# A change to a kernel

A Trainium2 kernel in Tile. Each change is traced through the code before it is run; then its result is given, and at the end why.

## The inputs

From the reference program:

~~~python
D_MODEL = 2048
BATCH = 1
SEQ = 256
DEPTH = 1
N_MEM = 256
MIX_W = D_MODEL // 2
GLA_HEADS = 4
GLA_DV = MIX_W // GLA_HEADS
GLA_DK = GLA_DV // 2
GLA_RANK = 16
GLA_TAU = 16.0
GLA_CHUNK = 64
SB_HEADS = 8
SB_DH = MIX_W // SB_HEADS
SB_BLOCK = 128
MEM_HEADS = 4
MEM_DH = MIX_W // MEM_HEADS
N_BRANCH = 3
D_FF = int(math.ceil(8 * D_MODEL / 3 / 256) * 256)
EPS = 1e-6
SPLIT_SIZES = [
    GLA_HEADS * GLA_DK,
    GLA_HEADS * GLA_DK,
    GLA_HEADS * GLA_DV,
    GLA_HEADS * GLA_DV,
    GLA_RANK,
    SB_HEADS * SB_DH,
    SB_HEADS * SB_DH,
    SB_HEADS * SB_DH,
    MEM_HEADS * MEM_DH,
    N_BRANCH * D_MODEL,
]
IN_W = int(sum(SPLIT_SIZES))
SPLIT_POINTS = [int(p) for p in np.cumsum(SPLIT_SIZES)[:-1]]
kernel_name = "hybrid_gla_stickbreaking_memxattn_gated"
_drawn_inputs = setup_inputs
def setup_inputs(seed: int = 0) -> dict:
    key = jax.random.key(seed)
    ks = jax.random.split(key, 24)
    L, D = DEPTH, D_MODEL
    def w(k, shape, fan_in):
        return jax.random.normal(k, shape, jnp.float32) * (fan_in ** -0.5)
    def gain(k, shape):
        return 1.0 + 0.02 * jax.random.normal(k, shape, jnp.float32)
    return {
        "x": jax.random.normal(ks[0], (BATCH, SEQ, D), jnp.float32),
        "mem": jax.random.normal(ks[1], (BATCH, N_MEM, D), jnp.float32),
        "attn_norm": gain(ks[2], (L, D)),
        "w_in": w(ks[3], (L, D, IN_W), D),
        "gla_w_a2": w(ks[4], (L, GLA_RANK, GLA_HEADS * GLA_DK), GLA_RANK),
        "gla_b_a": 0.1 * jax.random.normal(ks[5], (L, GLA_HEADS * GLA_DK), jnp.float32),
        "gla_out_norm": gain(ks[6], (L, GLA_DV)),
        "w_br_gla": w(ks[7], (L, GLA_HEADS * GLA_DV, D), GLA_HEADS * GLA_DV),
        "sb_q_norm": gain(ks[8], (L, SB_DH)),
        "sb_k_norm": gain(ks[9], (L, SB_DH)),
        "w_br_sb": w(ks[10], (L, SB_HEADS * SB_DH, D), SB_HEADS * SB_DH),
        "mem_norm": gain(ks[11], (L, D)),
        "w_mem_kv": w(ks[12], (L, D, 2 * MEM_HEADS * MEM_DH), D),
        "mem_q_norm": gain(ks[13], (L, MEM_DH)),
        "mem_k_norm": gain(ks[14], (L, MEM_DH)),
        "w_br_mem": w(ks[15], (L, MEM_HEADS * MEM_DH, D), MEM_HEADS * MEM_DH),
        "w_o": w(ks[16], (L, D, D), D),
        "ffn_norm": gain(ks[17], (L, D)),
        "w_gate_up": w(ks[18], (L, D, 2 * D_FF), D),
        "w_down": w(ks[19], (L, D_FF, D), D_FF),
    }
def setup_inputs(seed=0):
    import zlib
    import numpy as np
    out = dict(_drawn_inputs(seed))
    spreads = {}
    factors = {'attn_norm': 3.408,
     'gla_b_a': 4.056,
     'gla_out_norm': 8.0,
     'sb_q_norm': 29.378,
     'sb_k_norm': 25.3,
     'mem_norm': 8.0,
     'mem_q_norm': 8.0,
     'mem_k_norm': 8.0,
     'ffn_norm': 12.112}
    for name, (base, spread) in spreads.items():
        noise = np.random.default_rng([zlib.crc32(name.encode()), seed]).standard_normal(out[name].shape)
        drawn = base * np.exp(spread * noise) if base else spread * noise
        out[name] = __import__('jax').numpy.asarray(drawn.astype(out[name].dtype))
    for name, factor in factors.items():
        out[name] = (out[name] * factor).astype(out[name].dtype)
    return out
~~~

## The kernel

This version passes the check below.

~~~python
from contextlib import ExitStack
import numpy as np
import concourse.bass as bass
import concourse.tile as tile
from concourse import mybir
from concourse._compat import with_exitstack
F32 = mybir.dt.float32
F32R = mybir.dt.float32r
I32 = mybir.dt.int32
AF = mybir.ActivationFunctionType
ALU = mybir.AluOpType
AX = mybir.AxisListType
P = 128
T = 256
D = 2048
KD = D // P
NB = 512
KG = 4
MIX = 1024
GH, GDK, GDV, GR, GC = 4, 128, 256, 16, 64
SH, SD = 8, 128
MH, MD = 4, 256
FF = 5632
EPS = 1e-6
TAU = 16.0
SP = KG
PAD = 96
A_GA = 3072
O_GQ, O_GK, O_GV, O_GR, O_SQ = 0, 512, 1024, 2048, 3072
O_SK, O_SV, O_MQ, O_G = O_SQ + MIX, O_SQ + 2 * MIX, O_SQ + 3 * MIX, O_SQ + 4 * MIX
VECS = {
    "mem_norm": 16,
    "attn_norm": 16,
    "ffn_norm": 16,
    "mem_k_norm": 2,
    "mem_q_norm": 2,
    "gla_out_norm": 2,
    "sb_q_norm": 1,
    "sb_k_norm": 1,
}
C_ID, C_STRICT, C_CAUSAL = 0, P, 2 * P
C_R = 3 * P
R_LATER, R_ONES, R_TRI, R_REST, R_IND = (P * i for i in range(5))
R_W = R_IND + 2
C_W = C_R + R_W
def constants():
    i, j = np.arange(P)[:, None], np.arange(P)[None, :]
    same = (i // GC) == (j // GC)
    blocks = [
        i == j,
        i < j,
        i <= j,
        i > j,
        np.ones((P, P), bool),
        (i <= j) & same,
        i > j,
        (i // GC) == np.arange(P // GC)[None, :],
    ]
    scale = [1, 1, 1, 1, 1, 1 / TAU, 1 / TAU, 1 / TAU]
    return np.concatenate([b.astype(np.float32) * np.float32(s) for b, s in zip(blocks, scale)], 1)
@with_exitstack
def trunk(ctx: ExitStack, tc: tile.TileContext, a, out):
    nc = tc.nc
    PS = bass.MemoryType.PSUM
    dve, act, pe = nc.vector, nc.scalar, nc.tensor
    const = ctx.enter_context(tc.tile_pool(name="const", bufs=1))
    IT = 2 * NB
    dram = ctx.enter_context(tc.tile_pool(name="dram", bufs=1, space=bass.MemoryType.DRAM))
    free_raw, splits, turn = [], [], [0]
    def widen(name, raw, w, side="right"):
        pool = tc.alloc_tile_pool(name=name, bufs=1, side=side, reuse_waits="tile")
        free_raw.extend([(pool, raw, "raw")] * raw)
        splits.extend([(pool, w)] * w)
        return pool
    def give_up(pool):
        for x in (free_raw, splits):
            x[:] = [y for y in x if y[0] is not pool]
    def narrow(pool):
        give_up(pool)
        pool.release()
    pad = tc.alloc_tile_pool(name="pad", bufs=1, side="right")
    pad.tile([P, PAD], F32, name="pad")
    ring1 = widen("ring1", 3, 4)
    gog = tc.alloc_tile_pool(name="gog", bufs=2, side="right")
    small = ctx.enter_context(tc.tile_pool(name="small", bufs=2))
    main = ctx.enter_context(tc.tile_pool(name="main", bufs=1))
    xpool = ctx.enter_context(tc.tile_pool(name="xpool", bufs=1))
    fpool = ctx.enter_context(tc.tile_pool(name="fpool", bufs=1))
    ps = ctx.enter_context(tc.tile_pool(name="ps", bufs=4, space=PS))
    def acc():
        return ps.tile([P, NB], F32, tag="acc", name="acc", bufs=4)
    def tmp():
        return ps.tile([P, NB], F32, tag="tmp", name="tmp", bufs=4)
    background, making = [], set()
    def step():
        while background:
            try:
                return next(background[0])
            except StopIteration:
                background.pop(0)
    def flush():
        while background:
            step()
    def pipelined(stages, n, gap, pause=False):
        for r in range(n + gap * (len(stages) - 1)):
            for i in reversed(range(len(stages))):
                j = r - gap * i
                if 0 <= j < n:
                    stages[i](j)
                    yield
            if pause:
                yield
    def split(hi, lo, src, scale=None):
        if scale is None:
            act.copy(hi, src)
            dve.tensor_tensor(lo, src, hi.bitcast(F32), op=ALU.subtract)
        else:
            act.activation(hi, src, AF.Copy, scale=scale)
            dve.scalar_tensor_tensor(lo, src, scale, hi.bitcast(F32), op0=ALU.mult, op1=ALU.subtract)
    def rsqrt_mean(ss, n, width):
        m = small.tile([P, width], F32, name="rs_m", bufs=4)
        dve.tensor_scalar(m[:], ss, 1.0 / n, EPS, op0=ALU.mult, op1=ALU.add)
        h = small.tile([P, width], I32, name="rs_h", bufs=4)
        dve.tensor_scalar(h[:], m[:].bitcast(I32), 1, None, op0=ALU.logical_shift_right)
        yi = small.tile([P, width], I32, name="rs_i", bufs=4)
        dve.tensor_scalar(yi[:], h[:], float(0x5F3759DF), -1.0, op0=ALU.subtract, op1=ALU.mult)
        y = yi[:].bitcast(F32)
        for k in range(4):
            t = small.tile([P, width], F32, name="rs_t", bufs=4)
            dve.scalar_tensor_tensor(t[:], y, -0.5, y, op0=ALU.mult, op1=ALU.mult)
            dve.tensor_tensor(t[:], t[:], m[:], op=ALU.mult)
            yn = small.tile([P, width], F32, name=f"rs_y{k}", bufs=4)
            dve.scalar_tensor_tensor(yn[:], t[:], 1.5, y, op0=ALU.add, op1=ALU.mult)
            y = yn[:]
        return y
    def loads():
        slot = pool, bufs, tag = free_raw.pop(0)
        return pool.tile([P, KG, NB], F32, tag=tag, name="raw", bufs=bufs), lambda: free_raw.append(slot)
    def parts():
        turn[0] += 1
        pool, n = splits[turn[0] % len(splits)]
        return [pool.tile([P, IT], F32R, tag=f"w{x}", name=f"w{x}", bufs=n) for x in "hl"]
    kit, halves = None, []
    def piece():
        if kit is not None:
            return kit.tile([P, NB], F32, tag="cv", name="cv", bufs=8)
        if not halves:
            two = gog.tile([P, 2, NB], F32, name="two", tag="g_og")
            halves.extend([two[:, 1], two[:, 0]])
        return halves.pop()
    def gemm(xs, w, c0, row0=0, first=(), load=nc.sync.dma_start, fine=False):
        o = [acc() for _ in range(2)]
        nk = len(xs)
        sizes = list(first)
        sizes += [min(KG, nk - k) for k in range(sum(sizes), nk, KG)]
        k0 = 0
        for n in sizes:
            xp = [x() if callable(x) else x for x in xs[k0 : k0 + n]]
            raw, done = loads()
            r0 = row0 + k0
            load(raw[:, :n], w[c0 // NB, :, r0 : r0 + n])
            for g in range(0, n, 2):
                m = min(2, n - g)
                wh, wl = (x[:].rearrange("p (k n) -> p k n", k=2) for x in parts())
                split(wh[:, :m], wl[:, :m], raw[:, g : g + m])
                if g + m == n:
                    done()
                for t in range(2):
                    s = slice(t * P, (t + 1) * P)
                    for j in range(m):
                        xh, xl = xp[g + j]
                        k = k0 + g + j
                        pe.matmul(o[t][:], xh[:, s], wh[:, j], start=k == 0, stop=False)
                        pe.matmul(o[t][:], xh[:, s], wl[:, j], start=False, stop=False)
                        pe.matmul(o[t][:], xl[:, s], wh[:, j], start=False, stop=k == nk - 1)
                    if fine and t == 0:
                        step()
                step()
            k0 += n
        return o
    def sgemm(xs, forms, w, blks, p, row0=0, late=False, moved=True, base=None, end=False):
        nk = len(xs)
        o = {(t, j): acc() for t in range(2) for j in range(2)}
        x0, x1 = tmp(), tmp()
        c, q, loaded, begun = {}, {}, {}, set()
        def load(j, k):
            raw, done = loads()
            n = min(KG, nk - k)
            nc.sync.dma_start(raw[:, :n], w[blks[j], :, row0 + k : row0 + k + n])
            return raw, done
        def mm(dst, xp, wh, wl, last):
            xh, xl = xp
            pe.matmul(dst[:], xh, wh, start=id(dst) not in begun, stop=False, skip_group_check=True)
            begun.add(id(dst))
            pe.matmul(dst[:], xh, wl, start=False, stop=False, skip_group_check=True)
            pe.matmul(dst[:], xl, wh, start=False, stop=last, skip_group_check=True)
        def half(raw, g):
            wh, wl = (x[:].rearrange("p (k n) -> p k n", k=2) for x in parts())
            split(wh, wl, raw[:, g : g + 2])
            return wh, wl
        def prod(dst, left, b, last, *sums):
            for g in range(0, p, 2):
                for to, of in sums:
                    x, y = (q[i][0][:, g : g + 2] for i in (to, of))
                    dve.tensor_tensor(x, x, y, op=ALU.add)
                wh, wl = half(q[b][0], g)
                for i in range(2):
                    mm(dst, left[g + i], wh[:, i], wl[:, i], last and g + i == p - 1)
                step()
        def single(h, t):
            return [[x[:, t * P : (t + 1) * P] for x in xs[h * SP + i]] for i in range(SP)]
        def formed(f):
            return [[x[:, f, i] for x in forms] for i in range(SP)]
        def made():
            while id(forms) in making:
                step()
        def put(at, *src):
            if base and at[0]:
                v = base(at[1])
                dve.tensor_tensor(v, v, src[0][:], op=ALU.add)
                if len(src) > 1:
                    dve.tensor_tensor(v, v, src[1][:], op=ALU.subtract)
                return
            if late or at[0]:
                c[at] = piece()
                dst = c[at][:]
            else:
                dst = o[at][:]
                begun.add(id(o[at]))
            if len(src) == 1:
                act.copy(dst, src[0][:])
            else:
                dve.tensor_tensor(dst, src[0][:], src[1][:], op=ALU.subtract)
        def fetch(i, j, k):
            q[i] = load(j, k)
            loaded.update({(j, k + g): (q[i][0], g, None) for g in range(p, SP, 2)})
        def p1():
            fetch(21, 0, SP)
            prod(x0, single(1, 0), 21, False)
            put((0, 0), x0)
        def p2(last):
            fetch(11, 0, 0)
            prod(o[0, 0], single(0, 0), 11, last)
            if moved and not late:
                nc.gpsimd.dma_start(q[11][0][:, :p], q[21][0][:, :p], accum_op=ALU.add)
        def p3(last):
            if 12 not in q:
                fetch(12, 1, 0)
            prod(o[0, 1], formed(0), 12, last)
        def q4(last):
            prod(o[1, 0], single(0, 1), 11, last, *([] if moved and not late else [(11, 21)]))
        def p5():
            fetch(22, 1, SP)
            prod(x1, formed(1), 21, True, (21, 22))
            c["p5"] = piece()
            act.copy(c["p5"][:], x1[:])
        def p6():
            if 12 not in q:
                fetch(12, 1, 0)
            nc.gpsimd.dma_start(q[22][0][:, :p], q[12][0][:, :p], accum_op=ALU.add)
            prod(x0, formed(2), 21, False, (21, 12))
            put((0, 1), c["p5"], x0)
        def p7():
            prod(x0, formed(3), 22, True)
            put((1, 0), x0)
            put((1, 1), c["p5"], x0)
        def rest(j, k, last):
            if (j, k) not in loaded:
                raw, done = load(j, k)
                loaded.update({(j, k + g): (raw, g, done if g or k + 2 == nk else None) for g in (0, 2)})
            raw, g, done = loaded[j, k]
            wh, wl = half(raw, g)
            if done:
                done()
            for t in range(2):
                for i in range(2):
                    xp = [x[:, t * P : (t + 1) * P] for x in xs[k + i]]
                    mm(o[t, j], xp, wh[:, i], wl[:, i], (t, j) in last and i == 1)
            step()
        r0, r1 = ([(rest, j, k) for k in range(2 * SP, nk, 2)] for j in range(2))
        l21, l22, l11, l12 = (
            [(rest, j, k + g) for g in range(p, SP, 2)] for j, k in ((0, SP), (1, SP), (0, 0), (1, 0))
        )
        a, b, e, f, g, h, i = ((x,) for x in (p1, p2, p3, q4, p5, p6, p7))
        if late:
            seq = [a, *l21, b, *l11, *r0, *r1[:1], (made,), g, *l22, *r1[1:2], h, e, *l12, *r1[2:3], i, f, *r1[3:]]
        elif end:
            seq = [a, *l21, *r0, g, h, *l22, b, *l11, e, *l12, i, f, *r1]
        else:
            seq = [a, *l21, *r0[:2], g, *r0[2:], h, *l22, b, *l11, e, *l12, *r1[:2], i, *r1[2:3], f, *r1[3:]]
        uses = {21: [a, g, h, f, *l21], 22: [g, h, i, *l22], 11: [b, f, *l11], 12: [h, e, *l12]}
        into = {p2: [(0, 0)], p3: [(0, 1)], q4: [(1, 0)]}
        todo = [into.get(x[0], [(t, x[1]) for t in range(2)] if len(x) > 1 else []) for x in seq]
        gone = []
        for n, (what, *args) in enumerate(seq):
            left = {at for later in todo[n + 1 :] for at in later}
            last = [at for at in todo[n] if at not in left]
            what(*args, *([last] if args else [bool(last)] if what in into else []))
            for x, by in uses.items():
                if (what, *args) in by and not any(y in by for y in seq[n + 1 :]):
                    q[x][1]()
            for j in range(2):
                if j not in gone and (p7,) not in seq[n + 1 :] and not {(0, j), (1, j)} & left:
                    gone.append(j)
                    def result(t, j=j):
                        if (t, j) in c:
                            dve.tensor_tensor(c[t, j][:], o[t, j][:], c[t, j][:], op=ALU.add)
                            return c[t, j][:]
                        return o[t, j][:]
                    yield j, result
    def form_tiles():
        return [fpool.tile([P, 4, SP, P], F32R, name=f"s{x}", tag=f"s{x}") for x in "hl"]
    def make_forms(parts, place):
        def add(dst, a, b, op=ALU.add):
            dve.tensor_tensor(dst, a, b, op=op)
        def make():
            a = {}
            for k in range(2):
                for i in range(2):
                    at = piece()
                    a[i, k] = at[:].rearrange("p (k t) -> p k t", k=SP)
                    n = 0
                    for h, l in parts:
                        m = h.shape[1]
                        lo, hi = max(k * SP, n), min((k + 1) * SP, n + m)
                        if lo < hi:
                            add(
                                a[i, k][:, lo - k * SP : hi - k * SP],
                                *(x[:, lo - n : hi - n, i * P : (i + 1) * P].bitcast(F32) for x in (h, l)),
                            )
                        n += m
                    yield
            a11, a12, a21, a22 = a[0, 0], a[0, 1], a[1, 0], a[1, 1]
            for f, dst, x, y, op in (
                (1, a21, a22, a21, ALU.subtract),
                (3, a22, a12, a22, ALU.subtract),
                (2, a12, a21, a12, ALU.subtract),
                (0, a11, a11, a12, ALU.add),
            ):
                add(dst, x, y, op)
                yield
                split(place[0][:, f], place[1][:, f], dst)
                yield
            making.remove(id(place))
        making.add(id(place))
        background.append(make())
        return place
    def transpose(dst, src):
        pe.transpose(dst, src, ident)
    def load_T(tiles, src, gain, stage):
        have, at = set(), []
        for h, l in tiles:
            at += [(h[:, k], l[:, k]) for k in range(h.shape[1])]
        def chunk(k):
            if k not in have:
                g, G = (k, 1) if k < 2 else (k // 2 * 2, 2)
                have.update(range(g, g + G))
                r = stage.tile([P, 2, T], F32, name="xraw", tag="xraw", bufs=6)
                (nc.scalar if g == 0 and src is a["memT"] else nc.sync).dma_start(
                    r[:, :G], src[g * P : (g + G) * P, :].rearrange("(g p) t -> p g t", p=P)
                )
                if g == 0 and src is a["memT"]:
                    first()
                for j in range(G):
                    split(*at[g + j], r[:, j], gain[:, g + j : g + j + 1])
            return at[k]
        return [lambda k=k: chunk(k) for k in range(KD)]
    def token_rstd(name, src, r, n):
        ss = const.tile([P, 2], F32, name=f"{name}_ss")
        for t in range(2):
            raw, done = loads()
            x = raw[:].rearrange("p g n -> p (g n)")
            nc.sync.dma_start(x, src[t * P : (t + 1) * P, :])
            act.activation(x, x, AF.Square, accum_out=ss[:, t : t + 1])
            done()
            yield
        y = rsqrt_mean(ss[:], D, 2)
        dve.tensor_copy(r[:], y)
        dve.tensor_scalar(n[:], y, -1.0, None, op0=ALU.mult)
    def evac(dst, o, rstd):
        for t in range(2):
            act.activation(dst[:, t], o[t][:], AF.Copy, scale=rstd[:, t : t + 1])
    def project(dst, xs, w, c0, rstd):
        for n in range(0, MIX, NB):
            evac(dst[:, :, n : n + NB], gemm(xs, w, c0 + n), rstd)
    def normed_T(dst, src, heads, dim, gain, scratch, wait=0):
        for _ in range(wait):
            yield
        ss = small.tile([P, 2, heads], F32, name="hn_ss")
        for t in range(2):
            for n in range(0, MIX, NB):
                sq = scratch()
                act.activation(sq[:], src[:, t, n : n + NB], AF.Square)
                dve.tensor_reduce(
                    ss[:, t, n // dim : (n + NB) // dim],
                    sq[:].rearrange("p (h d) -> p h d", d=dim),
                    axis=AX.X,
                    op=ALU.add,
                )
            yield
        y = rsqrt_mean(ss[:].rearrange("p t h -> p (t h)"), dim, 2 * heads)
        for t in range(2):
            v = src[:, t].rearrange("p (h d) -> p h d", h=heads)
            dve.tensor_tensor(
                v, v, y[:, t * heads : (t + 1) * heads].unsqueeze(2).to_broadcast([P, heads, dim]), op=ALU.mult
            )
            yield
        yield
        e = dim // P
        for c in range(0, 8, 2 * e):
            for q in range(e):
                p = tmp()
                for i in range(2):
                    ch = c + q + i * e
                    for t in range(2):
                        transpose(p[:, i * T + t * P : i * T + (t + 1) * P], src[:, t, ch * P : (ch + 1) * P])
                d = dst[:, c + q : c + q + e + 1 : e, :]
                act.activation(d, p[:].rearrange("p (c t) -> p c t", c=2), AF.Copy, scale=gain[:, q : q + 1])
                yield
    w_in, w_kv = a["w_in"], a["w_mem_kv"]
    vecs = const.tile([P, sum(VECS.values())], F32, name="vecs")
    def first():
        nc.scalar.dma_start(vecs[:], a["vecs"])
        act.preload_act_table_set("natural_log_exp_and_others")
    gain, i = {}, 0
    for n, cols in VECS.items():
        gain[n] = vecs[:, i : i + cols]
        i += cols
    g_mem, g_attn, g_ffn = gain["mem_norm"], gain["attn_norm"], gain["ffn_norm"]
    g_mk, g_mq, g_sk = gain["mem_k_norm"], gain["mem_q_norm"], gain["sb_k_norm"]
    g_gla = gain["gla_out_norm"]
    opool = tc.alloc_tile_pool(name="mems", bufs=2, side="right", reuse_waits="tile")
    sec = tc.alloc_tile_pool(name="sec", bufs=1)
    def section(name, tag):
        return sec.tile([P, 2, MIX], F32, tag=tag, name=name)
    def pair(name):
        t = main.tile([P, 2, 2, MIX], F32, tag="resid", name=name)
        return t[:, 0], t[:, 1]
    def chunks(t):
        return t.rearrange("p a b -> p (a b)").rearrange("p (c t) -> p c t", c=8)
    free_raw.extend([(fpool, 1, "sh"), (fpool, 1, "sl"), (sec, 1, "d")])
    mk, mkT = section("mk", "a"), chunks(section("mkT", "b")[:])
    mv, mqT = pair("mv_mqT")
    mqT = chunks(mqT)
    mempool = tc.alloc_tile_pool(name="mempool", bufs=2)
    zeros = mempool.tile([P, NB], mybir.dt.bfloat16, name="zeros", bufs=1)
    dve.memset(zeros[:], 0.0)
    idle = tmp()
    for _ in range(10):
        pe.matmul(idle[:], zeros[:, :P], zeros[:], start=True, stop=True)
    def outT():
        return [opool.tile([P, 8, T], F32R, tag="o", name=f"o{x}", bufs=4) for x in "hl"]
    mems = load_T([outT(), outT()], a["memT"], g_mem, mempool)
    cst = const.tile([P, C_R], F32, name="cst")
    cr = const.tile([P, R_W], F32R, name="cr")
    r_mem, nr_mem, r_x, nr_x = (const.tile([P, 2], F32, name=n) for n in ("r_mem", "nr_mem", "r_x", "nr_x"))
    def load_consts():
        raw, done = loads()
        r = raw[:].rearrange("p g n -> p (g n)")
        nc.sync.dma_start(r[:, :C_W], a["consts"])
        act.copy(cst[:], r[:, :C_R])
        act.copy(cr[:], r[:, C_R:C_W])
        done()
        yield
    o = gemm(mems, w_kv, 0, first=(1, 1, 2, 2, 2))
    ident = cst[:, C_ID : C_ID + P]
    strict = cst[:, C_STRICT : C_STRICT + P]
    causal = cst[:, C_CAUSAL : C_CAUSAL + P]
    xtiles = [xpool.tile([P, KD, T], F32R, name=f"xT{x}", tag=f"xT{x}") for x in "hl"]
    xs = load_T([xtiles], a["xT"], g_attn, mempool)
    ind = cr[:, R_IND : R_IND + 2]
    later, ones, tri, rest = (cr[:, i : i + P] for i in (R_LATER, R_ONES, R_TRI, R_REST))
    g_sqs = const.tile([P, 1], F32, name="g_sqs")
    dve.tensor_scalar(g_sqs[:], gain["sb_q_norm"], SD**-0.5, None, op0=ALU.mult)
    background += [token_rstd("mem", a["mem"], r_mem, nr_mem), load_consts()]
    o1 = gemm(mems, w_kv, NB)
    flush()
    evac(mk[:, :, :NB], o, r_mem)
    evac(mk[:, :, NB:], o1, r_mem)
    def load_x():
        for k in range(0, KD, 2):
            xs[k]()
            yield
    background.append(normed_T(mkT, mk, MH, MD, g_mk, lambda: mempool.tile([P, NB], F32, name="hn_sq", tag="hn")))
    background.append(load_x())
    background.append(token_rstd("x", a["x"], r_x, nr_x))
    project(mv, mems, w_kv, MIX, r_mem)
    flush()
    xs = [x() for x in xs]
    give_up(fpool)
    give_up(sec)
    mempool.release()
    att = tc.alloc_tile_pool(name="att", bufs=2)
    pre = widen("pre", 1, 0, "left")
    opool.release()
    def ring(tag, bufs, dtype=F32):
        return att.tile([P, NB], dtype, tag=tag, name=tag, bufs=bufs)
    def ra():
        return ring("ra", 4)
    def rb():
        return ring("rb", 2)
    def rc():
        return ring("rc", 2, F32R)
    def rd():
        return ring("rd", 2, F32R)
    def outside(name):
        return dram.tile([P, 8, T], F32, name=name)
    def put_out(o, c, src):
        for i in range(src.shape[1] // T):
            v = att.tile([P, T], F32, name="out", tag="out", bufs=2)
            act.copy(v[:], src[:, i * T : (i + 1) * T])
            nc.scalar.dma_start(o[:, c + i], v[:])
    def fetch_out(o, place):
        high, low = place
        def work():
            raw, done = loads()
            v = raw[:].rearrange("p g n -> p (g n)").rearrange("p (c t) -> p c t", c=8)
            nc.sync.dma_start(v, o[:])
            yield
            for c in range(0, 8, 4):
                split(high[:, c : c + 4], low[:, c : c + 4], v[:, c : c + 4])
                if c == 4:
                    done()
                yield
        background.append(work())
        return high, low
    od_mem, od_sb = outside("od_mem"), outside("od_sb")
    m_pr, m_prT = {}, {}
    def m_scores(h):
        s = tmp()
        sv = s[:].rearrange("p (t m) -> p t m", t=2)
        for t in range(2):
            for e in range(2):
                c = 2 * h + e
                pe.matmul(sv[:, t], mqT[:, c, t * P : (t + 1) * P], mkT[:, c, :], start=e == 0, stop=e == 1)
        mx = small.tile([P, 2], F32, name="mx")
        dve.tensor_reduce(mx[:], sv, axis=AX.X, op=ALU.max)
        dve.tensor_scalar(mx[:], mx[:], -(MD**-0.5), None, op0=ALU.mult)
        m_pr[h] = pr = ra()[:].rearrange("p (a b) -> p a b", a=2)
        sm = small.tile([P, 2], F32, name="sm")
        for t in range(2):
            act.activation(
                pr[:, t], sv[:, t], AF.Exp, bias=mx[:, t : t + 1], scale=MD**-0.5, accum_out=sm[:, t : t + 1]
            )
        dve.reciprocal(sm[:], sm[:])
        for t in range(2):
            dve.tensor_scalar(pr[:, t], pr[:, t], sm[:, t : t + 1], None, op0=ALU.mult)
    def m_turn(h):
        pr = m_pr.pop(h)
        pt = tmp()
        for m in range(2):
            for t in range(2):
                transpose(pt[:, m * T + t * P : m * T + (t + 1) * P], pr[:, t, m * P : (m + 1) * P])
        m_prT[h] = prT = rb()[:].rearrange("p (a b) -> p a b", a=2)
        act.copy(prT.rearrange("p m t -> p (m t)"), pt[:])
    def m_out(h):
        prT = m_prT.pop(h)
        o = tmp()
        for e in range(2):
            for m in range(2):
                pe.matmul(
                    o[:, e * T : (e + 1) * T],
                    mv[:, m, h * MD + e * P : h * MD + (e + 1) * P],
                    prT[:, m],
                    start=m == 0,
                    stop=m == 1,
                )
        put_out(od_mem, 2 * h, o[:])
    def wide(dst, c0, p=SP):
        for j, result in sgemm(xs, sx, w_in, (c0 // NB, c0 // NB + 1), p):
            for t in range(2):
                v = dst[:, t, j * NB : (j + 1) * NB]
                act.activation(v, result(t), AF.Copy, scale=r_x[:, t : t + 1])
    sx = make_forms([xtiles], form_tiles())
    mq = section("mq", "d")
    evac(mq[:, :, :NB], gemm(xs, w_in, O_MQ), r_x)
    ring_a = widen("ring_a", 2, 2)
    evac(mq[:, :, NB:], gemm(xs, w_in, O_MQ + NB), r_x)
    flush()
    background.append(normed_T(mqT, mq, MH, MD, g_mq, ra, 3))
    background.append(pipelined((m_scores, m_turn, m_out), MH, 1))
    sq = section("sq", "a")
    wide(sq, O_SQ)
    sqT = []
    def q_T():
        sqT.append(chunks(section("sqT", "b")[:]))
        yield from normed_T(sqT[0], sq, SH, SD, g_sqs, ra, 3)
    background.append(q_T())
    sk = section("sk", "d")
    wide(sk, O_SK)
    flush()
    sqT = sqT[0]
    skT_sv = main.tile([P, 2, 2, MIX], F32, tag="resid", name="skT_sv")
    skT, sv_ = chunks(skT_sv[:, 0]), skT_sv[:, 1]
    background.append(normed_T(skT, sk, SH, SD, g_sk, ra, 3))
    wide(sv_, O_SV)
    def sigmoid(dst, o, t, table):
        if table:
            act.activation(dst, o, AF.Sigmoid, scale=r_x[:, t : t + 1])
        else:
            act.activation(dst, o, AF.Exp, scale=nr_x[:, t : t + 1])
            dve.tensor_scalar(dst, dst, 3e38, None, op0=ALU.min)
            act.activation(dst, dst, AF.Ln, bias=1.0)
            act.activation(dst, dst, AF.Exp, scale=-1.0)
    W = 3 * P
    def diagonal(x):
        return x[:, :W].rearrange("p (b q) -> p b q", b=3)[:, 0:3:2, :]
    strict2 = strict.unsqueeze(1).to_broadcast([P, 2, P])
    s_l, s_n = {}, {}
    def s_scores(h):
        z = tmp()
        pe.matmul(z[:, 0:T], skT[:, h, 0:P], sqT[:, h, :], start=True, stop=True)
        pe.matmul(z[:, T:W], skT[:, h, P:T], sqT[:, h, P:T], start=True, stop=True)
        s_l[h] = ls = ra()
        act.activation(ls[:, :W], z[:, :W], AF.Abs)
        act.activation(ls[:, :W], ls[:, :W], AF.Exp, scale=-1.0)
        act.activation(ls[:, :W], ls[:, :W], AF.Ln, bias=1.0)
        nl = rb()
        dve.scalar_tensor_tensor(nl[:, :W], z[:, :W], 0.0, ls[:, :W], op0=ALU.max, op1=ALU.add)
        dve.scalar_tensor_tensor(ls[:, :W], z[:, :W], 0.0, ls[:, :W], op0=ALU.min, op1=ALU.subtract)
        dve.tensor_tensor(diagonal(nl), diagonal(nl), strict2, op=ALU.mult)
        s_n[h] = nh, nlo = rc(), rd()
        split(nh[:, :W], nlo[:, :W], nl[:, :W])
    def s_rest(h):
        ls = s_l[h]
        r = tmp()
        for i, n in enumerate(s_n.pop(h)):
            pe.matmul(r[:, :W], later, n[:, :W], start=i == 0, stop=False)
            pe.matmul(r[:, P:T], ones, n[:, T:W], start=False, stop=i == 1)
        dve.tensor_tensor(ls[:, :W], ls[:, :W], r[:, :W], op=ALU.subtract)
        act.activation(ls[:, :W], ls[:, :W], AF.Exp)
        dve.tensor_tensor(diagonal(ls), diagonal(ls), strict2, op=ALU.mult)
    def s_out(h):
        ls = s_l.pop(h)
        o = tmp()
        pe.matmul(o[:, 0:T], sv_[:, 0, h * SD : (h + 1) * SD], ls[:, 0:T], start=True, stop=False)
        pe.matmul(o[:, P:T], sv_[:, 1, h * SD : (h + 1) * SD], ls[:, T:W], start=False, stop=True)
        put_out(od_sb, h, o[:, :T])
    flush()
    background.append(pipelined((s_scores, s_rest, s_out), SH, 1, True))
    gqk, gv = section("gqk", "a"), section("gv", "d")
    wide(gqk, O_GQ)
    wide(gv, O_GV)
    flush()
    sqT = None
    gr = section("gr", "b")
    for j, result in sgemm(xs, sx, w_in, (O_GR // NB, O_GR // NB + 1), SP):
        for t in range(2):
            sg, o = ra()[:], result(t)
            sigmoid(sg, o, t, False)
            v = gr[:, t, j * NB : (j + 1) * NB]
            act.activation(v, o, AF.Copy, scale=r_x[:, t : t + 1])
            dve.tensor_tensor(v, v, sg, op=ALU.mult)
    narrow(ring_a)
    opool = tc.alloc_tile_pool(name="opool", bufs=4, side="right", reuse_waits="tile")
    narrow(pre)
    gl = tc.alloc_tile_pool(name="gl", bufs=1, reuse_waits="tile")
    def pause(n):
        for _ in range(n):
            yield
    S = [gl.tile([P, GDV], F32, name=f"S{h}", bufs=1) for h in range(GH)]
    o_gla, g_og = [], []
    causal4 = causal.bitcast(I32).unsqueeze(1).to_broadcast([P, GH, P])
    def gla():
        for t in range(2):
            ls, e = ra(), rb()
            for i in range(2):
                nc.scalar.dma_start(e[i * GR : (i + 1) * GR], a["gla_w_a2"])
            nc.scalar.dma_start(ls[:], a["gla_b_a"])
            yield
            u = tmp()
            pe.matmul(u[:], gaT[:, t * P : (t + 1) * P], e[: 2 * GR], start=True, stop=True)
            dve.scalar_tensor_tensor(ls[:], u[:], r_x[:, t : t + 1], ls[:], op0=ALU.mult, op1=ALU.add)
            e = rb()
            act.activation(e[:], ls[:], AF.Abs)
            act.activation(e[:], e[:], AF.Exp, scale=-1.0)
            act.activation(e[:], e[:], AF.Ln, bias=1.0)
            dve.scalar_tensor_tensor(ls[:], ls[:], 0.0, e[:], op0=ALU.min, op1=ALU.subtract)
            lh, ll = rc(), rd()
            split(lh[:], ll[:], ls[:])
            yield from pause(4)
            sums = [(tri, tmp())] + ([(rest, tmp())] if t == 0 else [])
            dc = tmp()
            for w, dst in sums:
                pe.matmul(dst[:], w, lh[:], start=True, stop=False)
                pe.matmul(dst[:], w, ll[:], start=False, stop=True)
            for h in range(GH):
                for i, l in enumerate((lh, ll)):
                    pe.matmul(
                        dc[:, 2 * h : 2 * h + 2], l[:, h * GDK : (h + 1) * GDK], ind, start=i == 0, stop=i == 1
                    )
            b = sums[0][1]
            qe, ke = ra(), ra()
            act.activation(qe[:], b[:], AF.Exp)
            act.activation(ke[:], b[:], AF.Exp, scale=-1.0)
            dec = small.tile([P, 2 * GH], F32, name="g_dec")
            act.activation(dec[:], dc[:, : 2 * GH], AF.Exp)
            dve.scalar_tensor_tensor(qe[:], gqk[:, t, :512], GDK**-0.5, qe[:], op0=ALU.mult, op1=ALU.mult)
            dve.tensor_tensor(ke[:], gqk[:, t, 512:], ke[:], op=ALU.mult)
            if t == 0:
                kd = ra()
                act.activation(kd[:], sums[1][1][:], AF.Exp)
                dve.tensor_tensor(kd[:], gqk[:, t, 512:], kd[:], op=ALU.mult)
            yield from pause(3)
            def turned(src):
                p = tmp()
                for h in range(GH):
                    transpose(p[:, h * P : (h + 1) * P], src[:, h * GDK : (h + 1) * GDK])
                return p[:].rearrange("p (h t) -> p h t", h=GH)
            p = turned(qe)
            qT = ra()[:].rearrange("p (h t) -> p h t", h=GH)
            q2 = rb()[:, :T].rearrange("p (h t) -> p h t", h=GH)
            act.copy(qT[:, :, :GC], p[:, :, :GC])
            first_64 = dec[:].rearrange("p (h c) -> p h c", h=GH)[:, :, :1].to_broadcast([P, GH, GC])
            dve.tensor_tensor(qT[:, :, GC:], p[:, :, GC:], first_64, op=ALU.mult)
            act.copy(q2, p[:, :, GC:])
            yield from pause(2)
            p = turned(ke)
            keT = rb()[:].rearrange("p (h t) -> p h t", h=GH)
            dve.tensor_copy(keT, p)
            yield from pause(3)
            p, p2 = tmp(), tmp()
            for h in range(GH):
                pe.matmul(p[:, h * P : (h + 1) * P], keT[:, h], qT[:, h], start=True, stop=True)
            for h in range(GH):
                pe.matmul(p2[:, h * GC : (h + 1) * GC], keT[:, h], q2[:, h], start=True, stop=True)
            sT = ra()[:].rearrange("p (h t) -> p h t", h=GH)
            nc.gpsimd.memset(sT, 0.0)
            dve.copy_predicated(sT[:GC], causal4[:GC], p[:].rearrange("p (h t) -> p h t", h=GH)[:GC])
            dve.copy_predicated(
                sT[GC:, :, GC:], causal4[GC:, :, GC:], p2[:, :T].rearrange("p (h t) -> p h t", h=GH)[GC:]
            )
            yield from pause(3)
            og = gog.tile([P, GH, GDV], F32, name="g_og", tag="g_og")
            ss = small.tile([P, GH], F32, name="g_ss")
            vh = [gv[:, t, h * GDV : (h + 1) * GDV] for h in range(GH)]
            def pairs_of(into):
                return [into[h // 2][:, h % 2 * GDV : (h % 2 + 1) * GDV] for h in range(GH)]
            ov = pairs_of([tmp(), tmp()])
            for h in range(GH):
                pe.matmul(ov[h], sT[:, h], vh[h], start=h % 2 == 0, stop=t == 0, skip_group_check=True)
                if t == 1:
                    pe.matmul(ov[h], qT[:, h], S[h][:], start=False, stop=True, skip_group_check=True)
            if t == 0:
                d = pairs_of([tmp(), tmp()])
                for h in range(GH):
                    pe.matmul(d[h], kd[:, h * GDK : (h + 1) * GDK], vh[h], start=True, stop=True)
                    act.copy(S[h][:], d[h])
            yield from pause(3)
            for h in range(GH):
                act.activation(og[:, h], ov[h], AF.Square, accum_out=ss[:, h : h + 1])
                dve.tensor_copy(og[:, h], ov[h])
            y = rsqrt_mean(ss[:], GDV, GH)
            yield
            dve.tensor_tensor(og[:], og[:], y.unsqueeze(2).to_broadcast([P, GH, GDV]), op=ALU.mult)
            yield
            ogf = og[:].rearrange("p h d -> p (h d)")
            dve.tensor_tensor(ogf, ogf, gr[:, t], op=ALU.mult)
            yield
            g_og.append(ogf)
    def gla_T():
        o_gla.extend(outT())
        for t, ogf in enumerate(g_og):
            for c in range(0, 8, 4):
                for e_ in range(2):
                    p = tmp()
                    for q in range(2):
                        ch = c + e_ + 2 * q
                        transpose(p[:, q * P : (q + 1) * P], ogf[:, ch * P : (ch + 1) * P])
                    split(
                        *(x[:, c + e_ : c + e_ + 3 : 2, t * P : (t + 1) * P] for x in o_gla),
                        p[:, :T].rearrange("p (c t) -> p c t", c=2),
                        g_gla[:, e_ : e_ + 1],
                    )
                    yield
    steps = gla()
    next(steps)
    at_sb, at_mem = outT(), outT()
    o_mem = fetch_out(od_mem, at_mem)
    raw, done = loads()
    raw = raw[:].rearrange("p g n -> p (g n)")[:, : KD * GR].rearrange("p (k n) -> p k n", k=KD)
    nc.sync.dma_start(raw, a["w_ga"])
    p = tmp()
    w_ga = parts()[0][:, : KD * 2 * GR].rearrange("p (k n) -> p k n", k=KD)
    split(w_ga[:, :, :GR], w_ga[:, :, GR:], raw)
    done()
    for k, x in enumerate(xs):
        for i in range(2):
            pe.matmul(p[: 2 * GR, :T], w_ga[:, k], x[i], start=k + i == 0, stop=(k, i) == (KD - 1, 1))
        if k % 8 == 7:
            step()
    gaT = gl.tile([2 * GR, T], F32, name="gaT", bufs=1)
    dve.tensor_copy(gaT[:], p[: 2 * GR, :T])
    flush()
    background.append(steps)
    def to_chunks(src, n, hi, lo, gain):
        yield
        for c in range(0, 4, 2):
            p = tmp()
            for q in range(2):
                for t in range(2):
                    i = n + (c + q) * P
                    transpose(p[:, q * T + t * P : q * T + (t + 1) * P], src[t][:, i : i + P])
            if gain is None:
                split(*(x[:, c : c + 2].rearrange("p c t -> p (c t)") for x in (hi, lo)), p[:])
            else:
                for q in range(2):
                    i = n // P + c + q
                    split(hi[:, c + q], lo[:, c + q], p[:, q * T : (q + 1) * T], gain[:, i : i + 1])
            yield
    def pairs(t):
        return [(t[0][:, k], t[1][:, k]) for k in range(8)]
    merged = main.tile([P, 2, D], F32, name="merged", tag="resid")
    ysd = dram.tile([P, 2, D], F32, name="ysd")
    for n in range(0, D, NB):
        o = gemm(pairs(o_mem), a["w_br_mem"], n, fine=True)
        for t in range(2):
            act.copy(merged[:, t, n : n + NB], o[t][:])
        if n == NB:
            rest_of = background[:]
            background.clear()
            o_sb = fetch_out(od_sb, at_sb)
            background.extend(rest_of)
    for n in range(0, D, NB):
        if n + NB == D:
            flush()
            gl.release()
            att.release()
            sec.release()
            ring2 = widen("ring2", 3, 1, "left")
            kit = mrg = tc.alloc_tile_pool(name="mrg", bufs=1, reuse_waits="tile")
        o = gemm(pairs(o_sb), a["w_br_sb"], n, fine=True)
        for t in range(2):
            y = gl.tile([P, NB], F32, name="y", tag="y", bufs=2) if kit is None else piece()
            act.copy(y[:], o[t][:])
            nc.gpsimd.dma_start(ysd[:, t, n : n + NB], y[:])
    def merge(m, g, y):
        yield
        if y is None:
            dve.tensor_tensor(m, m, g, op=ALU.mult)
        else:
            dve.tensor_tensor(g, y, g, op=ALU.mult)
            dve.tensor_tensor(m, m, g, op=ALU.add)
    background.append(gla_T())
    tm, later_on = [], []
    for b in (2, 1, 0):
        if b == 0:
            flush()
            xo = pairs(o_gla)
        for n0 in range(0, D, 2 * NB):
            yr = []
            if b == 1:
                for n in (n0, n0 + NB):
                    yr.append(gog.tile([P, 2, NB], F32, name="yr", tag="g_og"))
                    nc.sync.dma_start(yr[-1][:], ysd[:, :, n : n + NB])
            gs = []
            k = (b * D + n0) // NB
            for j, result in sgemm(xs, sx, a["w_gate"], (k, k + 1), 4):
                gs.append([piece()[:] for t in range(2)])
                for t in range(2):
                    g = gs[-1][t]
                    act.activation(g, result(t), AF.Sigmoid, scale=r_x[:, t : t + 1])
                    m = merged[:, t, n0 + j * NB : n0 + (j + 1) * NB]
                    if b:
                        background.append(merge(m, g, yr[j][:, t] if b == 1 else None))
            if b:
                continue
            if n0 > 0:
                sm_ = make_forms(tm[:1], form_tiles())
            for n, g in zip((n0, n0 + NB), gs):
                y = gemm(xo, a["w_br_gla"], n)
                for t in range(2):
                    m = merged[:, t, n : n + NB]
                    dve.tensor_tensor(g[t], y[t][:], g[t], op=ALU.mult)
                    dve.tensor_tensor(m, m, g[t], op=ALU.add)
                if n == n0:
                    tm.append(outT())
                part = [x[:, n // NB % 2 * 4 : n // NB % 2 * 4 + 4] for x in tm[-1]]
                (background if len(tm) == 1 else later_on).append(
                    to_chunks([merged[:, t] for t in range(2)], n, *part, None)
                )
    background[:0] = later_on
    ms = pairs(tm[0]) + pairs(tm[1])
    hh = xpool.tile([P, KD, T], F32R, name="hh", tag="xTh")
    hl = xpool.tile([P, KD, T], F32R, name="hl", tag="xTl")
    x2 = None
    x2d = dram.tile([P, 2, D], F32, name="x2d")
    ss = small.tile([P, 2, 4], F32, name="x2_ss", bufs=1)
    for n0 in range(0, D, 2 * NB):
        xr = []
        for n in (n0, n0 + NB):
            xr.append(gog.tile([P, 2, NB], F32, name="xr", tag="g_og"))
            nc.sync.dma_start(xr[-1][:], a["x"][:, n : n + NB].rearrange("(t p) n -> p t n", p=P))
        for j, result in sgemm(ms, sm_, a["w_o"], (n0 // NB, n0 // NB + 1), SP, late=n0 == 0):
            if x2 is None:
                x2 = main.tile([P, 2, D], F32, name="x2", tag="resid")
            n = n0 + j * NB
            for t in range(2):
                v = x2[:, t, n : n + NB]
                dve.tensor_tensor(v, result(t), xr[j][:, t], op=ALU.add)
                act.activation(xr[j][:, t], v, AF.Square, accum_out=ss[:, t, n // NB : n // NB + 1])
                nc.gpsimd.dma_start(x2d[:, t, n : n + NB], v)
            k = n // P
            background.append(
                to_chunks([x2[:, t] for t in range(2)], n, hh[:, k : k + 4], hl[:, k : k + 4], g_ffn)
            )
    hs = [(hh[:, k], hl[:, k]) for k in range(KD)]
    s2 = small.tile([P, 2], F32, name="s2")
    dve.tensor_reduce(s2[:], ss[:], axis=AX.X, op=ALU.add)
    r2 = const.tile([P, 2], F32, name="r2")
    dve.tensor_copy(r2[:], rsqrt_mean(s2[:], D, 2))
    mrg.release()
    opool.release()
    gog.release()
    ring3 = widen("ring3", 0, 1)
    kit = ffn = tc.alloc_tile_pool(name="ffn", bufs=1, reuse_waits="tile")
    sf = make_forms([(hh, hl)], form_tiles())
    NF = FF // NB
    for part in (range(0, 4), range(4, 8), range(8, NF)):
        fs, tiles = [], []
        for i in part:
            for j, result in sgemm(hs, sf, a["w_gate_up"], (i, NF + i), 4 if i else 2, late=i == 0):
                if j == 0:
                    g = [piece()[:] for t in range(2)]
                    for t in range(2):
                        act.activation(g[t], result(t), AF.Silu, scale=r2[:, t : t + 1])
                    continue
                u = [piece()[:] for t in range(2)]
                for t in range(2):
                    dve.scalar_tensor_tensor(u[t], result(t), r2[:, t : t + 1], g[t], op0=ALU.mult, op1=ALU.mult)
            f = [kit.tile([P, 4, T], F32R, name=f"f{x}", bufs=4) for x in "hl"]
            background.append(to_chunks(u, 0, *f, None))
            tiles.append(f)
            fs += [(f[0][:, k], f[1][:, k]) for k in range(4)]
            if len(tiles) == 2:
                sd = main.tile([P, 2, 4, SP, P], F32R, name="sd", tag="resid")
                sd = make_forms(tiles, [sd[:, 0], sd[:, 1]])
        final = part[-1] == NF - 1
        if final:
            x2s = [fpool.tile([P, D], F32, tag=f"s{x}", name="x2s") for x in "hl"]
            for t in range(2):
                nc.gpsimd.dma_start(x2s[t][:], x2d[:, t])
        for n0 in range(0, D, 2 * NB):
            blks = (n0 // NB, n0 // NB + 1)
            end = final and n0 + 2 * NB == D
            base = (lambda j: x2s[1][:, n0 + j * NB : n0 + (j + 1) * NB]) if final else None
            for j, result in sgemm(
                fs, sd, a["w_down"], blks, 2 if end else SP, row0=4 * part[0], moved=end, base=base, end=end
            ):
                n = n0 + j * NB
                for t in range(2):
                    if not final:
                        v = piece()
                        act.copy(v[:], result(t))
                        nc.gpsimd.dma_start(x2d[:, t, n : n + NB], v[:], accum_op=ALU.add)
                        continue
                    width = NB // 2 if n + NB == D else NB
                    for c in range(0, NB, width):
                        v = x2s[t][:, n + c : n + c + width]
                        dve.tensor_tensor(v, v, result(t)[:, c : c + width], op=ALU.add)
                        q = nc.scalar if (t, n + c + width) == (1, D) else nc.sync
                        q.dma_start(out[t * P : (t + 1) * P, n + c : n + c + width], v)
    for pool in (ffn, ring3, ring2, ring1, pad):
        pool.release()
def kernel(**inputs):
    import concourse.bacc as bacc
    from concourse.bass_utils import run_bass_kernel_spmd
    def cols(v):
        return np.ascontiguousarray(v.reshape(-1, P).T)
    v = {k: np.asarray(x)[0] for k, x in inputs.items()}
    arrays = {
        "x": v["x"],
        "xT": np.ascontiguousarray(v["x"].T),
        "mem": v["mem"],
        "memT": np.ascontiguousarray(v["mem"].T),
        "gla_b_a": np.ascontiguousarray(np.broadcast_to(v["gla_b_a"], (P, v["gla_b_a"].size))),
        "consts": constants(),
    }
    def tiled(w):
        k, n = w.shape
        return np.ascontiguousarray(w.reshape(k // P, P, n // NB, NB).transpose(2, 1, 0, 3))
    w = v["w_in"]
    arrays["w_ga"] = np.ascontiguousarray(w[:, A_GA : A_GA + GR].reshape(KD, P, GR).transpose(1, 0, 2))
    w = np.concatenate([w[:, :A_GA], w[:, A_GA + GR :]], 1)
    arrays["w_in"] = tiled(w[:, :O_G])
    arrays["w_gate"] = tiled(w[:, O_G:])
    arrays["gla_w_a2"] = v["gla_w_a2"]
    arrays["vecs"] = np.concatenate([cols(v[n]) for n in VECS], 1)
    for n in ("w_mem_kv", "w_br_gla", "w_br_sb", "w_br_mem"):
        arrays[n] = tiled(v[n])
    arrays["w_o"] = tiled(v["w_o"])
    arrays["w_gate_up"] = tiled(v["w_gate_up"])
    arrays["w_down"] = tiled(v["w_down"])
    nc = bacc.Bacc("TRN2", target_bir_lowering=False, num_devices=1, dynamic_dma_scratch_size=2048)
    a = {
        n: nc.dram_tensor(f"in_{n}", x.shape, mybir.dt.from_np(x.dtype), kind="ExternalInput").ap()
        for n, x in arrays.items()
    }
    out = nc.dram_tensor("out", (T, D), F32, kind="ExternalOutput").ap()
    with tile.TileContext(nc) as tc:
        trunk(tc, a, out)
    r = run_bass_kernel_spmd(nc, [{f"in_{n}": x for n, x in arrays.items()}], core_ids=[0])
    return r.results[0]["out"][None]
~~~

## The check

Each version is built for the chip and then run in the instruction-level simulator with its race detector on. The run must end, and the outputs must be finite and agree with the reference within bounds. A version can fail by a data race, a semaphore race, a deadlock, NaN or inf, wrong values, a read of memory that it has not written, or a refusal by the build. The simulator fills memory that was never written with NaN and refuses most reads of bytes that still belong to an earlier tile. Tile gives a tile its slot at its first write; tiles of one tag take their slots in the order in which the code first writes them, while other ready work may be reordered; a deadlock over slots is found when the kernel is built. The race detector takes semaphore waits and drains, with what follows from them, as order. Queue order serves between TensorE's matmuls and transposes, except in the row-tile case below; on another engine it does not order a compute instruction's write after an earlier compute instruction's read, whatever the distance. It also counts as data races, when nothing orders them, two engines on one PSUM bank and 32-partition quadrant, reads included; two matmuls from different row tiles of one tiling mode into one bank and quadrant; and two Pool instructions in which different Q7 cores both read or both write the same 16 partitions, the cores being counted from each operand's start partition. A wait on an engine's compute instruction covers its earlier compute instructions. Most reads of SBUF or PSUM bytes last written under another tensor's name are refused, padding included.

## Change 1, to the kernel above

~~~diff
--- before.py
+++ after.py
@@ -210,7 +210,7 @@
         def single(h, t):
             return [[x[:, t * P : (t + 1) * P] for x in xs[h * SP + i]] for i in range(SP)]
         def formed(f):
-            return [[x[:, f, i] for x in forms] for i in range(SP)]
+            return [[x[:, f, i] for x in forms] for i in range(p)]
         def made():
             while id(forms) in making:
                 step()
@@ -310,7 +310,7 @@
                     yield j, result
     def form_tiles():
         return [fpool.tile([P, 4, SP, P], F32R, name=f"s{x}", tag=f"s{x}") for x in "hl"]
-    def make_forms(parts, place):
+    def make_forms(parts, place, p=SP):
         def add(dst, a, b, op=ALU.add):
             dve.tensor_tensor(dst, a, b, op=op)
         def make():
@@ -318,11 +318,11 @@
             for k in range(2):
                 for i in range(2):
                     at = piece()
-                    a[i, k] = at[:].rearrange("p (k t) -> p k t", k=SP)
+                    a[i, k] = at[:].rearrange("p (k t) -> p k t", k=SP)[:, :p]
                     n = 0
                     for h, l in parts:
                         m = h.shape[1]
-                        lo, hi = max(k * SP, n), min((k + 1) * SP, n + m)
+                        lo, hi = max(k * SP, n), min(k * SP + p, n + m)
                         if lo < hi:
                             add(
                                 a[i, k][:, lo - k * SP : hi - k * SP],
@@ -380,9 +380,6 @@
     def evac(dst, o, rstd):
         for t in range(2):
             act.activation(dst[:, t], o[t][:], AF.Copy, scale=rstd[:, t : t + 1])
-    def project(dst, xs, w, c0, rstd):
-        for n in range(0, MIX, NB):
-            evac(dst[:, :, n : n + NB], gemm(xs, w, c0 + n), rstd)
     def normed_T(dst, src, heads, dim, gain, scratch, wait=0):
         for _ in range(wait):
             yield
@@ -438,7 +435,7 @@
         return t[:, 0], t[:, 1]
     def chunks(t):
         return t.rearrange("p a b -> p (a b)").rearrange("p (c t) -> p c t", c=8)
-    free_raw.extend([(fpool, 1, "sh"), (fpool, 1, "sl"), (sec, 1, "d")])
+    free_raw.extend([(fpool, 1, "sl"), (sec, 1, "d")])
     mk, mkT = section("mk", "a"), chunks(section("mkT", "b")[:])
     mv, mqT = pair("mv_mqT")
     mqT = chunks(mqT)
@@ -450,7 +447,8 @@
         pe.matmul(idle[:], zeros[:, :P], zeros[:], start=True, stop=True)
     def outT():
         return [opool.tile([P, 8, T], F32R, tag="o", name=f"o{x}", bufs=4) for x in "hl"]
-    mems = load_T([outT(), outT()], a["memT"], g_mem, mempool)
+    mtiles = [outT(), outT()]
+    mems = load_T(mtiles, a["memT"], g_mem, mempool)
     cst = const.tile([P, C_R], F32, name="cst")
     cr = const.tile([P, R_W], F32R, name="cr")
     r_mem, nr_mem, r_x, nr_x = (const.tile([P, 2], F32, name=n) for n in ("r_mem", "nr_mem", "r_x", "nr_x"))
@@ -473,6 +471,8 @@
     g_sqs = const.tile([P, 1], F32, name="g_sqs")
     dve.tensor_scalar(g_sqs[:], gain["sb_q_norm"], SD**-0.5, None, op0=ALU.mult)
     background += [token_rstd("mem", a["mem"], r_mem, nr_mem), load_consts()]
+    smem = fpool.tile([P, 2, 4, 2, P], F32R, name="smem", tag="sh")
+    smem = make_forms(mtiles[:1], [smem[:, 0], smem[:, 1]], 2)
     o1 = gemm(mems, w_kv, NB)
     flush()
     evac(mk[:, :, :NB], o, r_mem)
@@ -484,7 +484,10 @@
     background.append(normed_T(mkT, mk, MH, MD, g_mk, lambda: mempool.tile([P, NB], F32, name="hn_sq", tag="hn")))
     background.append(load_x())
     background.append(token_rstd("x", a["x"], r_x, nr_x))
-    project(mv, mems, w_kv, MIX, r_mem)
+    mems = [x() for x in mems]
+    for j, result in sgemm(mems, smem, w_kv, (MIX // NB, MIX // NB + 1), 2):
+        for t in range(2):
+            act.activation(mv[:, t, j * NB : (j + 1) * NB], result(t), AF.Copy, scale=r_mem[:, t : t + 1])
     flush()
     xs = [x() for x in xs]
     give_up(fpool)
~~~

### Trace

1. The hunks in order.
 - `formed` builds `p` entries instead of `SP`.
 - `make_forms` takes `p=SP`; its signature is what this hunk alters.
 - Inside `make`, each piece view is cut to `[:, :p]` and `hi` becomes `min(k * SP + p, n + m)`.
 - `project` is removed.
 - `free_raw` loses `(fpool, 1, "sh")`.
 - `mtiles` names the two `outT()` pairs.
 - `smem`, `[P, 2, 4, 2, P]` F32R, is put on fpool tag "sh", and `make_forms(mtiles[:1], ..., 2)` is queued before `o1`.
 - The mv projection becomes a `sgemm` on `w_kv` blocks 2 and 3 with p=2. It touches four acc banks, two tmp banks, raw buffers and, through `piece()`, gog tag "g_og".

2. `formed` with p. Callers with p=4 get four entries as before. With p=2, `prod` indexes `left[g + i]` for g=0 and i=0,1, so two entries suffice. For `w_gate_up` with p=2 the forms are four wide and the first two are taken, which are the ones used. This closes.

3. Forms for p=2. `mtiles[0]` is a pair of [P, 8, T] tiles, so n=0 and m=8. For k=0, lo=0 and hi=2; for k=1, lo=4 and hi=6. The destination `a[i, k][:, 0:2]` is [P, 2, 128], matched by the source slices. `place[0][:, f]` of `smem[:, 0]` is [P, 2, 128], so `split` has matching shapes. The chunks 0..7 were written by the first gemm over `mems`, whose closures ran for all sixteen k. `smem` holds 2·4·2·128·4 = 8192 bytes per partition, and an "sh" tile of `form_tiles` holds 4·4·128·4 = 8192, so the tag does not grow. The later "sh" tile can take the slot once the sgemm's matmuls on `smem` end. Nothing fails here.

4. Do raw buffers run out, since `free_raw.pop(0)` on an empty list would raise? Entries are three from ring1, "sl" and "d": five. In the non-late sequence, 21 is held first, then 22 and 12 by p5 and p6, then 11 by p2: four held at p3. One is left, and `token_rstd` takes and returns it before its `yield`. After l12 the closure for 12 is returned, so during `r1[:2]` the holdings are 21, 22, 11 and one rest block. The earlier `r0` blocks return theirs at g=2, and during r0[:2] only 21 and one block are held. Supply suffices.

5. PSUM. The two accs of `o` and the two of `o1` are read by `evac` before the sgemm's four are first written. x0 and x1 hold two of four tmp banks; `normed_T` needs one at a time, so two slots remain to rotate. Four accs are one bank each, and mv's activation reads follow the last matmuls by tile dependency. No conflict shows.

6. `piece()` at this stage: `kit` is None, so pieces come from `gog.tile([P, 2, NB], name="two", tag="g_og")` with `bufs=2`, two halves each; `halves.pop()` gives `two[:, 0]` first and keeps `two[:, 1]` for the next caller. Count from the start:
 - smem's `make`: four pieces. G1 gives a11 and a21, G2 gives a12 and a22.
 - sgemm for mv: `late` is False and `base` None, so p1's (0, 0) and p6's (0, 1) go to `o`. `c["p5"]` takes G3 half 0, (1, 0) takes G3 half 1, (1, 1) takes G4 half 0.
 - Total seven; `halves` keeps G4 half 1.
 G3 needs a slot that G1 or G2 releases: smem's forms are flushed before the sgemm, so the accessors of neither depend on G3. G4 takes the other one's slot in the same way. Both close.

7. Next user: `sx = make_forms([xtiles], form_tiles())`, default p=4. Nothing between takes a piece: `normed_T` scratch comes from mempool and `token_rstd` uses `loads()`. Its loop runs `for k` then `for i`:
 - a[0, 0] = G4 half 1, the leftover.
 - a[1, 0] = G5 half 0.
 - a[0, 1] = G5 half 1.
 - a[1, 1] = G6 half 0.
 G5 takes the slot of G3, whose readers (p5's and p7's `put`, and `result(1)` for j=0) end with the mv sgemm. That closes. The four pieces now straddle three tiles over two slots.

8. Can G6 get a slot? Its first write is the `add` into a[1, 1]. At that point the slots hold G4 and G5.
 - G4 holds a11. Its last access is `(0, a11, a11, a12, ALU.add)` and the following `split` of a11. That needs a12, written by `(2, a12, a21, a12, ALU.subtract)`, which needs a21, written by `(1, a21, a22, a21, ALU.subtract)`, which reads a22 in G6.
 - G5 holds a21 and a12, both rewritten from values that come from a22.
 So the release of either slot depends on work that reads G6, while G6's first write waits for one of those releases. Could reordering break it? No: every link is a true data dependency, and a tile is released only after all its accessors. Could the slot be shared by half? No: the tag hands out whole [P, 2, NB] tiles.

9. Does the former count avoid it? Before the change nothing takes a piece ahead of `sx`, so `halves` is empty, a11 and a21 share one tile, a12 and a22 the other, and two slots hold all four. The odd seven introduced ahead of it shifts the alignment by half a tile. The disagreement with the passing constant `bufs=2` is resolved.

10. Remaining places: `project` has no other caller printed. `mems = [x() for x in mems]` gives tuples with `h[:, k]`, so `xs[h * SP + i]` indexes properly. The gpsimd accumulate DMAs read and write SBUF raws through tiles, ordered by tile dependencies. mv's writes cover 0..1023 in both t.

11. Forecast: the first fault met is the slot cycle on "g_og" at sx's a22. It is certain on every schedule, and it should surface when the schedule is built, before any value is computed. No other step found a fault.

Verdict before the run: it deadlocks (chance of passing: 3 in 100).

### Result

The version deadlocked.

~~~text
DeadlockException: Deadlock detected!
Tile two_1063 (needed by I-1064, InstTensorTensor from kernel.py::315) is waiting for a slot of tag 'g_og' of pool 'gog' (bufs=2); all of that tag's slots are held by two_1026, two_879.
Tile raw_1961 (needed by I-1962, InstDMACopy from kernel.py::189) is waiting for a slot of tag 'raw' (without tag= or offset=, a tile's tag is its name) of pool 'pre' (bufs=1); all of that tag's slots are held by raw_1492.
Tile wh_1571 (needed by I-1573, InstTensorCopy from kernel.py::115) is waiting for a slot of tag 'wh' (without tag= or offset=, a tile's tag is its name) of pool 'ring1' (bufs=4); all of that tag's slots are held by wh_1364, wh_1458, wh_1475, wh_1552.
Tile wh_1646 (needed by I-1648, InstTensorCopy from kernel.py::115) is waiting for a slot of tag 'wh' (without tag= or offset=, a tile's tag is its name) of pool 'ring_a' (bufs=2); all of that tag's slots are held by wh_1381, wh_1527.
Tile raw_1861 (needed by I-1862, InstDMACopy from kernel.py::189) is waiting for a slot of tag 'raw' (without tag= or offset=, a tile's tag is its name) of pool 'ring1' (bufs=3); all of that tag's slots are held by raw_1361, raw_1674, raw_1785.
Tile raw_1894 (needed by I-1895, InstDMACopy from kernel.py::189) is waiting for a slot of tag 'raw' (without tag= or offset=, a tile's tag is its name) of pool 'ring_a' (bufs=2); all of that tag's slots are held by raw_1569, raw_1826.
If the tiles on a line above must be live at the same time, raise bufs= for their tag or give some of them another tag.
  line 1003, in kernel: with tile.TileContext(nc) as tc:
~~~

## Trying a fix

Step 8 found this cycle, after the odd count of step 6. `two_1063` is its G6, first written by the add `I-1064`; the holders `two_879` and `two_1026` are G4 and G5 on `g_og`. The repair tried here drops G4's unused half before `sx`'s four pieces.

~~~diff
--- before.py
+++ after.py
@@ -575,4 +575,5 @@
                 v = dst[:, t, j * NB : (j + 1) * NB]
                 act.activation(v, result(t), AF.Copy, scale=r_x[:, t : t + 1])
+    halves.clear()
     sx = make_forms([xtiles], form_tiles())
     mq = section("mq", "d")
~~~

With `halves` empty, `sx` puts a11 and a21 in one tile and a12 and a22 in another, so two slots hold all four once the mv readers end. The six later sgemms of this phase take eighteen pieces, an even number, so pairing matches the passing kernel. The dropped half was never written and costs no space. The remaining risk is a fault in the new mv projection that the deadlock hid, such as a race; steps 2 to 5 recount cleanly. Chance of passing: 90 in 100.

The patched version passed the check.

The run confirms that with `halves` emptied before `sx` the build finishes and the check passes; the patched version was not run on a chip. The patch cures the fault. It gives up one unused half tile and no part of the change. The same line would also serve right after the mv `sgemm` loop. No hunk of the change was tested alone.

## Why change 1 failed

The rule that decides the case is that a slot of "g_og" is freed only after all accessors of its whole tile, while the code makes the last uses of both held tiles depend on a22. The message gives the waiting tile and the two holders; the code gives the chain.

In the kernel before the change nothing took a piece ahead of `sx`, so its four pieces filled exactly two tiles, which fit `bufs=2`.

On a chip. The build stops while the instructions are being ordered, so no program exists and nothing reaches a chip.

The trace in hindsight. The forecast was right, by the real cause. Steps 6 to 8 decided it.

One slip, harmless, in step 7: "p5's and p7's `put`". p5 has no `put`; it writes the piece by `act.copy(c["p5"][:], x1[:])`, and the readers are p6's `put((0, 1), c["p5"], x0)` and p7's `put((1, 1), c["p5"], x0)`. The release it argues still holds.

The patched version keeps the raw count, the `smem` shapes and the PSUM use of steps 3 to 5, and it passes, so no fault was hidden there that the check finds.

To carry over. When a change adds callers of an allocator that hands out halves of a pooled tile, count the pieces taken before each later group: an odd total can spread four mutually dependent pieces over three tiles where the tag has two slots.
